# A change to a kernel

A Trainium2 kernel in raw Bass. Each change is traced through the code before it is run; then its result is given, and at the end why.

## The inputs

From the reference program:

~~~python
D_MODEL = 2048
BATCH = 1
SEQ = 256
DEPTH = 1
CHUNK = 64
N_MIXERS = 4
CONV_KERNEL = 31
LN_EPS = 1e-5
RWKV_HEAD_DIM = 64
RWKV_HEADS = D_MODEL // RWKV_HEAD_DIM
DECAY_LORA = 96
AAA_LORA = 96
GATE_LORA = 256
GN_EPS = 64e-5
SHORT_KERNEL = 3
FOX_HEAD_DIM = 128
FOX_HEADS = D_MODEL // FOX_HEAD_DIM
Q_BLOCK = 128
D_FF = 4 * D_MODEL
RMS_EPS = 1e-6
HEAD_DIM = 128
N_GDN_HEADS = 8
N_MOBA_HEADS = 8
GDN_WIDTH = N_GDN_HEADS * HEAD_DIM
MOBA_WIDTH = N_MOBA_HEADS * HEAD_DIM
MIX_WIDTH = GDN_WIDTH + MOBA_WIDTH
IN_PROJ_WIDTH = 4 * GDN_WIDTH + 2 * N_GDN_HEADS + 3 * MOBA_WIDTH
GDN_CONV = 4
GDN_CHUNK = 64
MOBA_BLOCK = 256
MOBA_TOPK = 3
MOBA_Q_CHUNK = 64
REL_BUCKETS = 32
REL_MAX_DIST = 128
MEM_LEN = 256
N_XATTN_HEADS = 4
XATTN_WIDTH = N_XATTN_HEADS * HEAD_DIM
D_FF_2 = 5632
FFN_CONV = 3
EPS = 1e-6
NEG = -1e30
_drawn_inputs = setup_inputs
def setup_inputs(seed=0):
    out = dict(first_inputs(seed))
    for name, value in second_inputs(seed + 1).items():
        if name != "x":
            out[name + "_2"] = value
    return out
def setup_inputs(seed=0):
    import zlib
    import numpy as np
    out = dict(_drawn_inputs(seed))
    spreads = {}
    factors = {'norm1_g': 3.925,
     'norm2_g': 2.963,
     'cc_b_in': 3.185,
     'cc_ln_g': 3.297,
     'cc_ln_b': 3.362,
     'mix_norm_g_2': 3.254,
     'gdn_norm_g_2': 8.0,
     'moba_norm_g_2': 4.376,
     'xattn_norm_g_2': 8.0,
     'mem_norm_g_2': 8.0,
     'ffn_norm_g_2': 12.363,
     'ffn_conv_b_2': 18.167,
     'final_norm_g_2': 7.895}
    for name, (base, spread) in spreads.items():
        noise = np.random.default_rng([zlib.crc32(name.encode()), seed]).standard_normal(out[name].shape)
        drawn = base * np.exp(spread * noise) if base else spread * noise
        out[name] = __import__('jax').numpy.asarray(drawn.astype(out[name].dtype))
    for name, factor in factors.items():
        out[name] = (out[name] * factor).astype(out[name].dtype)
    return out
~~~

## The kernel

This version passes the check below. Parts that the changes do not touch are left out, as marked.

~~~python
from contextlib import ExitStack
import numpy as np
import concourse.bass as bass
from concourse import mybir
F32 = mybir.dt.float32
F32R = mybir.dt.float32r
ALU = mybir.AluOpType
ACT = mybir.ActivationFunctionType
AX = mybir.AxisListType
P = 128
T = 256
TT = T // P
D = 2048
KT = D // P
COLS = 512
CT = COLS // P
# ... lines 17 to 29 left out
CHUNK = 64
# ... lines 31 to 39 left out
def rel_buckets(distance):
    max_exact = BUCKETS // 2
    nf = np.maximum(distance, 1).astype(np.float32)
# ... lines 43 to 49 stand in the diff
    same = (i // CHUNK) == (j // CHUNK)
    out = {
        "identity": i == j,
        "ones": np.ones((P, P), bool),
        "cumsum": same & (i <= j),
        "same_chunk": same,
# ... lines 56 to 66 stand in the diff
    hot = (rel_buckets(np.maximum(distance, 0))[None, :] == np.arange(BUCKETS)[:, None]).astype(np.float32)
    neg = np.where(distance >= 0, 0, NEG).astype(np.float32)
    return hot, np.broadcast_to(neg, (NM, BIAS_W)).copy()
# ... lines 70 to 75 left out
    at, n = {}, 0
    for name, tiles in VECTORS:
        at[name] = n
        n += tiles
    for name, tiles, taps in FILTERS:
        at[name] = n
# ... lines 82 to 84 left out
class Signal:
    def __init__(self, handle, step=1):
        self.handle, self.step, self.count, self.values, self.rehearsing = handle, step, 0, {}, True
    def mark(self, *key):
        self.count += self.step
        if key:
            self.values[key] = self.count
        return self.handle, self.step
    def note(self, *key):
        self.values[key] = self.count
    def at(self, *key):
        if self.rehearsing:
            return self.handle, self.values.get(key, 1)
        return self.handle, self.values[key]
# ... lines 99 to 106 left out
        before = self.holder.get(i)
        self.holder[i], self.place[key] = key, i
        return self.buffers[i], self.given.get(before, [])
    def at(self, *key):
        return self.buffers[self.place.get(key, 0)]
    def give(self, key, *signals):
        self.given[key] = [s.last() for s in signals]
class Threads:
# ... lines 115 to 120 left out
    def step(self):
        for work in list(self.live):
# ... lines 123 to 139 left out
    def __init__(self, hi, lo, both=None):
        self.hi, self.lo, self.both = hi, lo, both
# ... lines 142 to 164 left out
STRIP = P // CT
EARLY = KT // SLOT_K * 2
WARM = 5
WIDE_K = SLOT_K * COLS // PAIR
class Kernel:
    def __init__(self, nc, stack, dram):
        self.nc, self.stack, self.dram = nc, stack, dram
        self.signals = []
        self.pe_done, self.act_done, self.dve_done, self.pool_done = (
            self.new_signal(n) for n in ("pe_done", "act_done", "dve_done", "pool_done"))
# ... lines 175 to 183 left out
        self.rings = [self.acc, self.bank, self.sq, self.tmp, self.gate, self.glu, self.ffn_pad, self.ffn_gate] = [
            Ring(b) for b in (self.acc_buf, self.bank_buf, self.sq_buf, self.tmp_buf, self.gate_buf, self.glu_buf,
                              self.ffn_pad_buf, self.ffn_gate_buf)]
        self.rewind()
    def new_signal(self, name, step=1):
        self.signals.append(Signal(self.stack.enter_context(self.nc.semaphore(name)), step))
# ... lines 190 to 192 left out
    def psum(self, name, shape):
        return self.stack.enter_context(self.nc.psum_tensor(name, shape, F32))[:]
    def col(self, name, i, n=1):
# ... lines 196 to 201 stand in the diff
            self.normed = self.sbuf("h_plain", [P, KT, T], F32, early)
        self.h = side_by_side(self.sbuf("h_operand", [P, KT, 2, T], F32R))
        self.mem_k = self.sbuf("mem_k", [P, NX, T])
# ... lines 205 to 212 left out
        self.sq_buf = [self.sbuf("squares", [P, CT, T])]
        self.tmp_buf = [self.sbuf(f"scratch{i}", [P, CT, T]) for i in range(2)]
        self.square_sum = [b.rearrange("p k t -> p (k t)") for b in self.tmp_buf]
        rows = self.sbuf("rows", [P, 2, T])
        self.row = {norm: rows[:, i % 2, :] for i, norm in enumerate(NORMS)}
        self.double_gain = self.sbuf("double_gain", [P, KT])
        self.mask = self.sbuf("masks", [P, len(MASKS), P])
# ... lines 220 to 236 left out
        first, second = (b.rearrange("p k t -> p (k t)") for b in self.tmp_buf)
# ... lines 238 to 259 left out
        by_token = lambda x: x.rearrange("p k t -> p (k t)").rearrange("p (t h n) -> p t h n", t=TT, h=CT)
        self.v_beta = self.o = [by_token(x[:, 3]) for x in self.inputs]
        self.z_tok = [by_token(z) for z in self.z]
# ... lines 263 to 272 stand in the diff
        self.cross_q = self.inputs[0][:, 0]
        self.cross_e = [x.rearrange("p k t -> p (k t)") for x in (*(self.inputs[1][:, 1 + i] for i in range(3)), self.inputs[0][:, 1])]
# ... lines 275 to 292 left out
    def plan(self):
        d = self.dram
        self.parts, self.slots, self.on_pool, self.order = [], {}, [], {}
        def product(key, name, col, pool, k0=0, n=D):
            first = len(self.parts)
# ... lines 298 to 301 left out
        def wide(key, name, col, k0=0, n=D, in_turn=False):
            steps, rows = [], range(k0, k0 + n, WIDE_K * P)
# ... lines 304 to 310 left out
        for b in range(D // PAIR):
            first = len(self.parts)
# ... lines 313 to 356 left out
def by_head(bank):
    return bank.rearrange("p (h n) -> p h n", h=CT)
def four(mask):
    return mask.unsqueeze(1).broadcast_to([P, CT, P])
def cut(t):
    return slice(t * P, (t + 1) * P)
# ... lines 363 to 383 left out
def act_hi(k, act, i):
# ... lines 385 to 389 left out
    act.activation(k.w_hi[i % SPLIT], raw_of(k, i), ACT.Copy).then_inc(*k.act_done.mark("w_hi", i))
def dve_lo(k, dve, i):
# ... lines 392 to 394 left out
    dve.tensor_tensor(k.w_lo[i % SPLIT], raw_of(k, i), k.w_hi[i % SPLIT].bitcast(F32), ALU.subtract).then_inc(
        *k.dve_done.mark("w_lo", i))
def pool_lo(k, pool, i):
# ... lines 398 to 400 left out
    pool.tensor_tensor(k.w_lo[i % SPLIT], k.w_raw[i % RAW], k.w_hi[i % SPLIT].bitcast(F32), ALU.subtract).then_inc(
        *k.pool_done.mark("w_lo", i))
def pe_product(k, pe, key, x, ready, tokens_out=False, k_tiles=range(KT), held=None, opening=True, closing=True,
# ... lines 404 to 410 left out
    for s, i in enumerate(k.slots[key]):
        hi, lo = k.w_hi[i % SPLIT], k.w_lo[i % SPLIT]
        pe.wait_ge(*k.lo_done(i))
        for part in range(TT if tokens_out else CT):
            for kk in range(SLOT_K):
# ... lines 416 to 428 left out
                for j, (stationary, moving) in enumerate(triples):
                    first = opening and n_k == 0 and j == 0
# ... lines 431 to 436 left out
def pe_plain_product(k, pe, key, x, ready, tokens_out=False, every=CT):
# ... lines 438 to 440 left out
    for s, i in enumerate(k.slots[key]):
        w = k.w_raw[i % RAW]
        pe.wait_ge(*k.w_landed[i % RAW].at(i))
        for part in range(TT if tokens_out else CT):
            for kk in range(SLOT_K):
# ... lines 446 to 449 left out
                first, final = kt == 0, kt == KT - 1
# ... lines 451 to 502 left out
    sums = psum.rearrange("p (k a t) -> p k a t", a=2, t=T)
    return sums[:, :, 0, :], sums[:, :, 1, :]
def act_first_row(k, act, out, key, half):
    act.wait_ge(*k.pe_done.at(*key, half))
    act.activation(out, two_rows(k.acc.at(*key, half))[0], ACT.Copy).then_inc(*k.act_done.mark("first row", *key, half))
def dve_second_row(k, dve, out, key, half):
    dve.wait_ge(*k.act_done.at("first row", *key, half))
    dve.tensor_tensor(out, out, two_rows(k.acc.at(*key, half))[1], ALU.add).then_inc(*k.dve_done.mark("rows added", *key, half))
    k.acc.give((*key, half), k.dve_done)
def dve_wide_residual(k, dve, key, b, half, before):
# ... lines 513 to 516 left out
    for n, row in enumerate(two_rows(k.acc.at(*key, half))):
        if n:
            dve.wait_ge(*k.dve_done.last())
        dve.tensor_tensor(x, x, row, ALU.add).then_inc(*k.dve_done.mark("added", *key, half))
# ... lines 521 to 538 left out
def act_part(k, act, x, g, n, src, made, name):
    act.wait_ge(*made)
    act.activation(x.hi[:, g * CT:g * CT + n, :], src, ACT.Copy).then_inc(*k.act_done.mark("hi", name, g))
def dve_part(k, dve, x, g, n, src, name):
    hi = x.hi[:, g * CT:g * CT + n, :]
    dve.wait_ge(*k.act_done.at("hi", name, g))
    dve.tensor_tensor(x.lo[:, g * CT:g * CT + n, :], src, hi.bitcast(F32), ALU.subtract).then_inc(
        *k.dve_done.mark("lo", name, g))
def act_pair(k, act, x, n, src, made, name):
    act.wait_ge(*made)
    act.activation(x.hi[:, n * PT:(n + 1) * PT, :], src, ACT.Copy).then_inc(*k.act_done.mark("hi", name, n))
def dve_pair(k, dve, x, n, src, name):
    hi = x.hi[:, n * PT:(n + 1) * PT, :]
    dve.wait_ge(*k.act_done.at("hi", name, n))
    dve.tensor_tensor(x.lo[:, n * PT:(n + 1) * PT, :], src, hi.bitcast(F32), ALU.subtract).then_inc(*k.dve_done.mark("lo", name, n))
def act_squares(k, act, name, g, src, made, gain=None, into=0):
# ... lines 555 to 580 left out
            dve.tensor_tensor(out[:, 0:n], out[:, 0:n], out[:, n:2 * n], ALU.add).then_inc(*k.dve_done.mark("sums", name))
def pe_total(k, pe, norm):
    bank, free = k.bank.take("total", norm)
# ... lines 584 to 600 left out
        done = dve.scalar_tensor_tensor(out=out[:, t, :], in0=src[:, t, :], scalar=k.col(gain, g * CT + t), in1=k.row[norm],
                                        op0=ALU.mult, op1=ALU.mult)
# ... lines 603 to 622 left out
def dve_residual(k, dve, key, b, acc, before, bias=None):
# ... lines 624 to 629 left out
        done = dve.tensor_tensor(x, x, y, ALU.add)
# ... lines 631 to 636 left out
def tiles_of(b, half):
    first = b * CT + (half or 0) * PT
# ... lines 639 to 644 left out
        done = act.activation(x.hi[:, n, :], k.x[:, n, :], ACT.Copy, scale=gain_column(k, gain, n))
# ... lines 646 to 650 left out
        done = dve.scalar_tensor_tensor(out=x.lo[:, n, :], in0=k.x[:, n, :], scalar=gain_column(k, gain, n),
                                        in1=x.hi[:, n, :].bitcast(F32), op0=ALU.mult, op1=ALU.subtract)
# ... lines 653 to 658 left out
def dve_prepare_then_squares(k, dve, norm, b, gain, x):
    def work():
# ... lines 661 to 673 left out
        tiles = slice(n * PT, (n + 1) * PT)
# ... lines 675 to 682 left out
        tiles = slice(g * CT, (g + 1) * CT)
# ... lines 684 to 691 left out
    bank, free = k.bank.take("total", norm)
# ... lines 693 to 708 left out
def pe_conformer(k, pe):
# ... lines 710 to 715 left out
        bank, free = k.bank.take("mem column")
# ... lines 717 to 725 left out
        bank, free = k.bank.take("bias rows")
# ... lines 727 to 733 left out
    def add_to_mean(b):
        bank = k.bank.at("mean")
        pe.wait_ge(*k.dve_done.at("u", b))
        pe.wait_ge(*k.dve_done.at("u", b + 1))
        for n in range(CT):
            t, rows = b * PT + n, slice(n * STRIP, (n + 1) * STRIP)
# ... lines 740 to 758 left out
        bank, free = k.bank.take("variance")
# ... lines 760 to 783 left out
def act_conformer(k, act):
# ... lines 785 to 826 left out
        columns = k.bank.at("mem column")[:, 0:T].rearrange("p (t n) -> p t n", t=TT)[:, :, 0]
# ... lines 828 to 830 left out
    def gates(b):
# ... lines 832 to 840 left out
        for t in range(PT):
            src = psum[:, t * T:(t + 1) * T] if b else g[:, t, :]
# ... lines 843 to 898 left out
def dve_conformer(k, dve):
    dve.memset(k.mean, 0.0).then_inc(*k.dve_done.mark("zeros"))
    for bank in k.bank_buf:
# ... lines 902 to 922 left out
    def convolve(b):
        src = k.glu.at(b)
# ... lines 925 to 1016 left out
    def low(b):
# ... lines 1018 to 1020 left out
        dve.tensor_tensor(k.conv_operand.lo[:, part, :], k.u[:, part, :], hi, ALU.subtract).then_inc(
# ... lines 1022 to 1029 left out
    dve.wait_ge(*k.bias_stored.at("one row"))
    def add(b):
        before = [k.act_done.at("squares", "norm1", b), k.x_landed[PT * b].at(0), k.x_landed[PT * b + 1].at(0)]
# ... lines 1033 to 1092 left out
def dve_mlp(k, dve):
    def scale(c, b, half):
# ... lines 1095 to 1097 left out
        dve.wait_ge(*k.dve_done.at("rows added", "w1", c, b, half))
# ... lines 1099 to 1108 left out
    def add(c, b, half):
        before = [k.dve_done.at("added", "w2", c - 1, b, half)] if c else [k.act_done.at("squares", "norm2", b)]
# ... lines 1111 to 1127 left out
    bank, free = k.bank.take("total", "mix_norm")
# ... lines 1129 to 1132 left out
        done = pe.matmul(bank[:, n * T:(n + 1) * T], k.m("ones"), k.square_sum[n][:, 0:T], start=True, stop=True)
# ... lines 1134 to 1155 left out
    dve.tensor_tensor(r2, r2, r1, ALU.mult).then_inc(*k.dve_done.mark("row", "mix_norm"))
# ... lines 1157 to 1164 left out
def pe_gates(k, pe):
# ... lines 1166 to 1168 left out
    bank, free = k.bank.take("token column")
# ... lines 1170 to 1173 left out
        done = pe.transpose(bank[:, cut(t)], k.row["mix_norm"][:, cut(t)], k.m("identity"))
    done.then_inc(*k.pe_done.mark("token column"))
    yield
    bank, free = k.bank.take("b and a")
    for f in free:
        pe.wait_ge(*f)
    pe.wait_ge(*k.pool_done.at("w_ba padded"))
# ... lines 1181 to 1190 left out
    bank, free = k.bank.take("b and a turned")
    for f in free:
        pe.wait_ge(*f)
    pe.wait_ge(*k.act_done.at("b and a rows"))
    for t in range(TT):
        done = pe.transpose(bank[:, t * n:(t + 1) * n], k.ba_rows[:, cut(t)], k.m("identity")[0:n, 0:n])
# ... lines 1197 to 1201 left out
    bank, free = k.bank.take("sums of g")
# ... lines 1203 to 1211 left out
    for odd, at in ((0, bank[:, NCH * NG:]), (1, ends)):
# ... lines 1213 to 1217 left out
def act_gates(k, act):
    n = 2 * NG
    act.wait_ge(*k.landed["w_ba"].at(0))
    act.activation(k.w_ba_hi[:, 0:KT * n], k.w_ba, ACT.Copy).then_inc(*k.act_done.mark("w_ba_hi"))
    act.wait_ge(*k.landed["heads"].at(0))
# ... lines 1223 to 1227 left out
    columns = k.bank.at("token column")[:, 0:T].rearrange("p (t n) -> p t n", t=TT)[:, :, 0]
    act.activation(k.token_col, columns, ACT.Copy).then_inc(*k.act_done.mark("token column"))
# ... lines 1230 to 1232 left out
    act.activation(k.ba_rows, k.bank.at("b and a")[0:n, 0:T], ACT.Copy).then_inc(*k.act_done.mark("b and a rows"))
# ... lines 1234 to 1250 left out
    act.activation(ab, ab, ACT.Ln, bias=k.m("ones")[:, 0:1]).then_inc(*k.act_done.mark("softplus log"))
# ... lines 1252 to 1256 left out
    for odd, src in ((0, k.bank.at("sums of g")[:, NCH * NG:]), (1, k.bank.at("ends of odd chunks"))):
        act.activation(k.ends[:, :, odd, :], src[:, 0:TT * NG].rearrange("p (t n) -> p t n", t=TT), ACT.Exp).then_inc(
# ... lines 1259 to 1264 left out
def dve_gates(k, dve):
# ... lines 1266 to 1268 left out
    dve.tensor_tensor(k.w_ba_lo[:, 0:KT * n], k.w_ba, k.w_ba_hi[:, 0:KT * n].bitcast(F32), ALU.subtract).then_inc(
# ... lines 1270 to 1274 left out
    dve.wait_ge(*k.landed["heads"].at(0))
    dve.tensor_tensor(e, k.ba[:, :, NG:2 * NG], wide(k.dt_bias), ALU.add).then_inc(*k.dve_done.mark("a plus bias"))
    dve.wait_ge(*k.act_done.at("beta exp"))
    dve.tensor_scalar(k.beta, k.beta, 1.0, None, ALU.add).then_inc(*k.dve_done.mark())
# ... lines 1279 to 1281 left out
    dve.scalar_tensor_tensor(out=sp, in0=e, scalar=0.0, in1=ab, op0=ALU.max, op1=ALU.add).then_inc(*k.dve_done.mark())
# ... lines 1283 to 1289 left out
    bank = k.bank.at("sums of g")
# ... lines 1291 to 1295 left out
    dve.wait_ge(*k.dve_done.last())
    dve.tensor_tensor(k.k_decay, whole, k.cum, ALU.subtract).then_inc(*k.dve_done.mark("k_decay log"))
# ... lines 1298 to 1312 stand in the diff
            pe.wait_ge(*f)
        return bank
    yield
    bank = open_bank("sums of squares", g)
    for n, name in enumerate("qk"):
        pe.wait_ge(*k.act_done.at("squares", name, g))
        for h in heads:
            done = pe.matmul(bank[h * STRIP:(h + 1) * STRIP, n * T:(n + 1) * T], k.m("ones")[:, 0:STRIP], k.qk_squares[n][:, h, :],
# ... lines 1321 to 1323 left out
    bank = open_bank("sums turned", g)
    pe.wait_ge(*k.act_done.at("rows of sums", g))
    for n in range(2 * TT):
        done = pe.transpose(bank[:, cut(n)], k.sums_by_row[:, cut(n)], k.m("identity"))
    done.then_inc(*k.pe_done.mark("sums turned", g))
    yield
    for t in range(TT):
        bank = open_bank("rows", g, t)
# ... lines 1332 to 1334 left out
        done.then_inc(*k.pe_done.mark("rows", g, t))
    yield
    for t in range(TT):
        bank = open_bank("kk", g, t)
        for h, r in in_halves:
            keys = kt[:, h, cut(t)][:, r]
            done = pe.matmul(by_head(bank)[r, h, r], keys, keys, start=True, stop=True)
        done.then_inc(*k.pe_done.mark("kk", g, t))
        bank = open_bank("qk", g, t)
        for h, r in in_halves:
            done = pe.matmul(by_head(bank)[r, h, r], qt[:, h, cut(t)][:, r], kt[:, h, cut(t)][:, r], start=True, stop=True)
# ... lines 1346 to 1356 stand in the diff
            done = pe.transpose(bank[:, cut(h)], k.qk_t[t][:, h, :], k.m("identity"))
        done.then_inc(*k.pe_done.mark("qk turned", g, t))
        yield
    for t in range(TT):
        bank = open_bank("k turned", g, t)
        for h in heads:
# ... lines 1363 to 1394 stand in the diff
        done.then_inc(*k.pe_done.mark("v", g, t))
        bank = open_bank("w", g, t)
        pe.wait_ge(*k.act_done.at("kb", g, t))
        for h in heads:
            done = pe.matmul(bank[:, cut(h)], k.kb[:, t, h, :], k.u_t[t][:, h, :], start=True, stop=True)
        done.then_inc(*k.pe_done.mark("w", g, t))
    yield
    def carried(c):
        t, r, bank = c // TT, half_of(c), open_bank("carried", g, c)
# ... lines 1404 to 1409 left out
        bank = k.bank.at("inter", g, t) if c == 3 else open_bank("inter", g, t)
# ... lines 1411 to 1421 left out
        bank = open_bank("grown", g, c)
# ... lines 1423 to 1430 left out
    def intra(t):
        bank = open_bank("intra", g, t)
        pe.wait_ge(*k.dve_done.at("v new", g, 2 * t + 1))
        pe.wait_ge(*k.act_done.at("qk turned", g, t))
# ... lines 1435 to 1454 left out
def act_delta(k, act, g):
    heads = range(CT)
# ... lines 1457 to 1465 left out
    act.activation(k.sums_by_row, k.bank.at("sums of squares", g), ACT.Copy).then_inc(*k.act_done.mark("rows of sums", g))
    k.bank.give(("sums of squares", g), k.act_done)
    act.wait_ge(*k.dve_done.at("g"))
    for t in range(TT):
        for h in heads:
            c = g * CT + h
            act.activation(k.u_t[t][:, h, :], k.m("cumsum"), ACT.Copy, scale=k.g[:, t, c:c + 1]).then_inc(
                *k.act_done.mark("g by column", g, t))
    yield
    bank = k.bank.at("sums turned", g).rearrange("p (n t h r) -> p n t h r", n=2, t=TT, h=CT)
# ... lines 1476 to 1483 left out
    for t in range(TT):
        d = k.decay[t]
        act.wait_ge(*k.dve_done.at("decay log", g, t))
        for h in heads:
            act.activation(d[:, h, :], d[:, h, :], ACT.Exp, bias=k.cum[:, t, g * CT + h:g * CT + h + 1]).then_inc(
                *k.act_done.mark("decay", g, t))
    yield
# ... lines 1491 to 1499 stand in the diff
        yield
    for t in range(TT):
        bank = k.bank.at("k turned", g, t)
        act.wait_ge(*k.pe_done.at("k turned", g, t))
        act.wait_ge(*k.dve_done.at("factors", g))
        for h in heads:
            c = g * CT + h
            act.activation(k.kb[:, t, h, :], bank[:, cut(h)], ACT.Copy, scale=k.beta_decay[:, t, c:c + 1]).then_inc(
                *k.act_done.mark("kb", g, t))
        for h in heads:
            c = g * CT + h
            act.activation(k.kd[:, t, h, :], bank[:, cut(h)], ACT.Copy, scale=k.k_decay[:, t, c:c + 1]).then_inc(
                *k.act_done.mark("kd", g, t))
# ... lines 1513 to 1524 stand in the diff
        act.wait_ge(*k.pe_done.at("v", g, t))
        act.activation(k.a[t], by_head(k.bank.at("v", g, t)), ACT.Copy).then_inc(*k.act_done.mark("v", g, t))
        k.bank.give(("v", g, t), k.act_done)
        act.wait_ge(*k.pe_done.at("w", g, t))
        act.activation(k.a_t[t], by_head(k.bank.at("w", g, t)), ACT.Copy).then_inc(*k.act_done.mark("w", g, t))
        k.bank.give(("w", g, t), k.act_done)
    yield
    def inter(t):
        bank, rows = k.bank.at("inter", g, t), slice(0, P) if t else slice(CHUNK, P)
        act.wait_ge(*k.pe_done.at("inter", g, 2 * t + 1))
        for h in heads:
            c = g * CT + h
            act.activation(k.o[g][rows, t, h, :], bank[rows, cut(h)], ACT.Copy, scale=k.grown[rows, t, c:c + 1]).then_inc(
# ... lines 1538 to 1548 left out
    for t in range(TT):
        act.wait_ge(*k.dve_done.at("o", g, t))
        for h in heads:
            c = g * CT + h
            act.activation(k.decay[t][:, h, :], k.o[g][:, t, h, :], ACT.Square, accum_out=k.o_small[:, 0, t, c:c + 1]).then_inc(
# ... lines 1554 to 1559 left out
    act.activation(root, root, ACT.Exp, scale=-0.5).then_inc(*k.act_done.mark("o roots", g))
    yield
    yield
# ... lines 1563 to 1574 stand in the diff
    dve.wait_ge(*k.act_done.at("logs", g))
    dve.tensor_scalar(k.half_log[:, :, hs], k.logs[:, 1, :, hs], 0.5, None, ALU.mult).then_inc(*k.dve_done.mark("half log", g))
    unit_q, unit_k = k.unit[:, 0, :, hs], k.unit[:, 1, :, hs]
    dve.wait_ge(*k.dve_done.at("half log", g))
    for t in range(TT):
        dve.wait_ge(*k.act_done.at("g by column", g, t))
        for h in heads:
            c = g * CT + h
            u = k.u_t[t][:, h, :]
            done = dve.scalar_tensor_tensor(out=u, in0=k.m("identity"), scalar=k.half_log[:, t, c:c + 1], in1=u, op0=ALU.mult,
# ... lines 1585 to 1593 left out
    for t in range(TT):
        dve.wait_ge(*k.pe_done.at("rows", g, t))
        dve.tensor_tensor(k.decay[t], four(k.m("causal_neg")), by_head(k.bank.at("rows", g, t)), ALU.subtract).then_inc(
# ... lines 1597 to 1599 left out
    for t in range(TT):
        bank = k.bank.at("kk", g, t)
        dve.wait_ge(*k.pe_done.at("kk", g, t))
        dve.wait_ge(*k.pe_done.at("sums turned", g))
        dve.wait_ge(*k.act_done.at("decay", g, t))
        for h in heads:
            c = g * CT + h
            done = dve.scalar_tensor_tensor(out=k.a[t][:, h, :], in0=bank[:, cut(h)], scalar=k.beta_unit[:, t, c:c + 1],
                                            in1=k.decay[t][:, h, :], op0=ALU.mult, op1=ALU.mult)
        done.then_inc(*k.dve_done.mark("a", g, t))
        k.bank.give(("kk", g, t), k.dve_done)
# ... lines 1611 to 1643 stand in the diff
        t, r = c // TT, half_of(c)
        v = k.a[t]
        dve.wait_ge(*k.pe_done.at("carried", g, c))
        dve.wait_ge(*k.act_done.at("v", g, t))
        dve.tensor_tensor(v[r], v[r], by_head(k.bank.at("carried", g, c))[r], ALU.subtract).then_inc(*k.dve_done.mark("v new", g, c))
        k.bank.give(("carried", g, c), k.dve_done)
    def grow(c):
        t, bank = c // TT, k.bank.at("grown", g, c)
        dve.wait_ge(*k.pe_done.at("grown", g, c))
        if c == 0:
            dve.tensor_copy(state_of(k, c), by_head(bank)).then_inc(*k.dve_done.mark("state", g, c))
# ... lines 1655 to 1662 left out
    def out(t):
        o, bank = k.o[g][:, t], by_head(k.bank.at("intra", g, t))
        dve.wait_ge(*k.pe_done.at("intra", g, t))
        dve.wait_ge(*k.act_done.at("inter", g, t))
        if t == 0:
            first, rest = slice(0, CHUNK), slice(CHUNK, P)
            dve.tensor_copy(o[first], bank[first]).then_inc(*k.dve_done.mark())
            dve.tensor_tensor(o[rest], o[rest], bank[rest], ALU.add).then_inc(*k.dve_done.mark("o", g, t))
        else:
            dve.tensor_tensor(o, o, bank, ALU.add).then_inc(*k.dve_done.mark("o", g, t))
# ... lines 1673 to 1697 left out
    for t in range(TT):
        factor = k.o_small[:, 0, t, hs].unsqueeze(2).broadcast_to([P, CT, HD])
        done = dve.tensor_tensor(k.o[g][:, t], k.o[g][:, t], factor, ALU.mult)
    done.then_inc(*k.dve_done.mark("normed o", g))
    yield
    yield
# ... lines 1704 to 1716 stand in the diff
def pe_turn(k, pe, name, g, src, ready):
    for half in range(2):
        bank, free = k.bank.take(name, g, half)
# ... lines 1720 to 1722 left out
        for n in range(CT):
            h, t = half * 2 + n // TT, n % TT
            done = pe.transpose(bank[:, cut(n)], src(t, h), k.m("identity"))
# ... lines 1726 to 1732 left out
def pe_moba(k, pe, h):
# ... lines 1734 to 1736 left out
    blocks = [(0, 0, 0), (1, 0, P), (1, 1, 2 * P)]
    def open_bank(*key):
        bank, free = k.bank.take(*key)
        for f in free:
            pe.wait_ge(*f)
        return bank
    bank = open_bank("moba", "scores", h)
# ... lines 1744 to 1746 left out
        done = pe.matmul(bank[:, t * P:t * P + (t + 1) * P], q[:, cut(t)], keys[:, 0:(t + 1) * P], start=True, stop=True)
# ... lines 1748 to 1751 left out
    bank = open_bank("moba", "turned", h)
    pe.wait_ge(*k.act_done.at("moba", "exp", h))
    for i, (t, n, at) in enumerate(blocks):
        done = pe.transpose(bank[:, cut(i)], e[:, at:at + P], k.m("identity"))
    done.then_inc(*k.pe_done.mark("moba", "turned", h))
    yield
    bank = open_bank("moba", "out", h)
    pe.wait_ge(*k.act_done.at("moba", "turned", h))
    pe.wait_ge(*k.act_done.at("moba", 4 + g))
    for i, (t, n, at) in enumerate(blocks):
        done = pe.matmul(bank[:, cut(t)], p_t[:, cut(i)], k.v_own[:, n, own], start=n == 0, stop=n == t)
    done.then_inc(*k.pe_done.mark("moba", "out", h))
    yield
def act_moba(k, act, h):
# ... lines 1766 to 1776 left out
    act.activation(p_t[:, 0:3 * P], k.bank.at("moba", "turned", h)[:, 0:3 * P], ACT.Copy).then_inc(*k.act_done.mark("moba", "turned", h))
    k.bank.give(("moba", "turned", h), k.act_done)
    yield
    bank = k.bank.at("moba", "out", h)
    act.wait_ge(*k.pe_done.at("moba", "out", h))
    act.activation(k.mq[g][:, h % CT, :], bank[:, 0:T], ACT.Copy).then_inc(*k.act_done.mark())
    for t in range(TT):
        act.activation(e[:, cut(t)], bank[:, cut(t)], ACT.Square, accum_out=small[:, 2, t:t + 1]).then_inc(
# ... lines 1785 to 1787 left out
def dve_moba(k, dve, h):
    e, small, bias = k.moba_e[h % 3][:, 0:512], k.moba_small[:, h], k.bias_sb[:, h, :]
    src = k.bank.at("moba", "scores", h)
# ... lines 1791 to 1796 left out
    for t in range(TT):
        seg = slice(t * P, t * P + (t + 1) * P)
        dve.scalar_tensor_tensor(out=e[:, seg], in0=src[:, seg], scalar=HD ** -0.5, in1=bias[:, (1 - t) * P:T], op0=ALU.mult,
                                 op1=ALU.add).then_inc(*k.dve_done.mark("moba", "biased", h))
# ... lines 1801 to 1828 left out
def dve_moba_norm(k, dve, g):
# ... lines 1830 to 1834 left out
    dve.scalar_tensor_tensor(out=root, in0=root, scalar=HD * 1e-6, in1=squares, op0=ALU.mult, op1=ALU.add).then_inc(
        *k.dve_done.mark("moba sums", g))
    dve.wait_ge(*k.act_done.at("moba roots", g))
    rows = k.mq[g].rearrange("p h (t n) -> p (h t) n", t=TT)
    factor = root.rearrange("p h t -> p (h t)").unsqueeze(2).broadcast_to([P, CT * TT, HD])
    dve.tensor_tensor(rows, rows, factor, ALU.mult).then_inc(*k.dve_done.mark("moba normed", g))
# ... lines 1841 to 1845 left out
def in_turn(heads, depth, then=None):
    waiting, live = list(heads), []
# ... lines 1848 to 1868 left out
    yield from counted(in_turn([head(h) for h in range(CT)], 3))
    yield from counted(norm(0))
    yield from counted(idle(max(0, SECOND_HEADS_AT - steps)))
    yield from counted(in_turn([head(h) for h in range(CT, NM)], 3, norm(1)))
# ... lines 1873 to 1909 left out
def act_mixer(k, act):
    d = k.dram
    def start():
# ... lines 1913 to 1916 left out
        act.dma_start(k.dt_bias, d["dt_bias"].partition_broadcast(P)).then_inc(*k.landed["heads"].mark(0))
        act.dma_start(k.a_log, d["a_log"].partition_broadcast(P)).then_inc(*k.landed["heads"].mark(0))
# ... lines 1919 to 1941 left out
    def copy_tokens(b):
# ... lines 1943 to 1945 left out
        for t in range(TT):
            act.activation(half[:, t, :], psum[:, t * COLS:(t + 1) * COLS], ACT.Copy, scale=k.token_col[:, t:t + 1]).then_inc(
# ... lines 1948 to 1982 left out
def dve_mixer(k, dve):
# ... lines 1984 to 1987 left out
    def taps(g, part, out):
        for j in range(GDN_K):
            for t in range(CT):
                w = k.col("gdn_conv_w_2", (part * NG + g * CT + t) * GDN_K + j)
                tap = k.pad[:, t, j:j + T]
                if j == 0:
                    dve.wait_ge(*k.dve_done.at("padded", g, part))
                    if t == 0 and g == 0 and part == 0:
                        dve.wait_ge(*k.pool_done.at("pad zeros"))
# ... lines 1997 to 2025 left out
    def add(b):
# ... lines 2027 to 2044 left out
def pool_mixer(k, pool):
    pool_wide_product(k, pool, ("w2", N_MLP - 1, CT - 1))
    def zeros():
        pool.wait_ge(*k.pe_done.at("w2", N_MLP - 1, CT - 1))
        pool.wait_ge(*k.dve_done.at("mlp over"))
        pool.wait_ge(*k.landed["more masks"].at(0))
        pool.memset(k.pad[:, :, 0:GDN_K - 1], 0.0).then_inc(*k.pool_done.mark("pad zeros"))
        for w in (k.w_ba_hi, k.w_ba_lo):
            pool.memset(w[:, KT * 2 * NG:].bitcast(F32), 0.0).then_inc(*k.pool_done.mark("w_ba padded"))
# ... lines 2054 to 2063 left out
def pe_cross(k, pe):
    def open_bank(*key):
        bank, free = k.bank.take(*key)
        for f in free:
            pe.wait_ge(*f)
        return bank
    def scores(h):
        bank = open_bank("cross", "scores", h)
# ... lines 2072 to 2076 left out
        bank = open_bank("cross", "turned", h)
# ... lines 2078 to 2084 left out
        bank = open_bank("cross", "out", h)
# ... lines 2086 to 2096 left out
        bank = open_bank("cross column")
# ... lines 2098 to 2147 left out
        columns = k.bank.at("cross column")[:, 0:T].rearrange("p (t n) -> p t n", t=TT)[:, :, 0]
        act.activation(k.cross_col, columns, ACT.Copy, scale=HD ** -0.5).then_inc(*k.act_done.mark("cross column"))
# ... lines 2150 to 2182 left out
def dve_cross(k, dve):
# ... lines 2184 to 2191 left out
    def maxima(h):
        src, neg_max = k.bank.at("cross", "scores", h), k.cross_small[:, h, 0, :]
# ... lines 2194 to 2202 left out
    def shares(h):
        e, total, inv = k.cross_e[h], k.cross_small[:, h, 1, :], k.cross_small[:, h, 2, :]
# ... lines 2205 to 2267 left out
    bank, free = k.bank.take("total", "final2")
# ... lines 2269 to 2275 left out
        done = pe.matmul(bank[:, 0:T], k.m("ones"), k.tmp_buf[1][:, t, :], start=False, stop=t == CT - 1, skip_group_check=True)
# ... lines 2277 to 2340 left out
def dve_ffn(k, dve):
# ... lines 2342 to 2382 left out
    def add(p, b, half):
# ... lines 2384 to 2407 left out
    for n in range(KT // PT):
        pair = k.x[:, n * PT:(n + 1) * PT, :]
# ... lines 2410 to 2509 left out
~~~

## The check

Each version is built for the chip and then run in the instruction-level simulator with its race detector on. The run must end, and the outputs must be finite and agree with the reference within bounds. A version can fail by a data race, a semaphore race, a deadlock, NaN or inf, wrong values, a read of memory that it has not written, or a refusal by the build. The simulator fills memory that was never written with NaN and refuses most reads of bytes that still belong to an earlier tile.

## Change 1, to the kernel above

~~~diff
--- before.py
+++ after.py
@@ -43,7 +43,9 @@
     large = max_exact + (np.log(nf / np.float32(max_exact)) / np.float32(np.log(128 / max_exact))
                          * np.float32(BUCKETS - max_exact)).astype(np.int32)
     return np.where(distance < max_exact, distance, np.minimum(large, BUCKETS - 1))
-MASKS = ["identity", "ones", "cumsum", "same_chunk", "causal_neg", "merge1"] + [f"merge{n}_t" for n in range(1, 7)]
+BLOCK = 32
+MASKS = ["identity", "ones", "cumsum", "same_chunk", "causal_neg", "blocks_1", "blocks_2"]
+BLOCK_MASKS = ["identity", "merge1"] + [f"merge{n}_t" for n in range(1, 6)]
 BIAS_W = 384
 def masks():
     i, j = np.arange(P)[:, None], np.arange(P)[None, :]
@@ -56,11 +58,14 @@
     }
     out = {k: v.astype(np.float32) for k, v in out.items()}
     out["causal_neg"] = np.where(same & (i >= j), 0, NEG).astype(np.float32)
-    for n in range(1, 7):
+    i, j = i[:BLOCK], j[:, :BLOCK]
+    blocks = [i == j]
+    for n in range(1, 6):
         m = ((i >> n) == (j >> n)) & (((i >> (n - 1)) & 1) == 1) & (((j >> (n - 1)) & 1) == 0)
-        if n == 1:
-            out["merge1"] = m.astype(np.float32)
-        out[f"merge{n}_t"] = m.T.astype(np.float32)
+        blocks += [m, m.T] if n == 1 else [m.T]
+    blocks = np.concatenate(blocks + [np.zeros((BLOCK, BLOCK), bool)], axis=1).astype(np.float32)
+    for n in range(2):
+        out[f"blocks_{n + 1}"] = np.tile(blocks[:, n * P:(n + 1) * P], (P // BLOCK, 1))
     return np.stack([out[k] for k in MASKS], axis=1)
 def bucket_rows():
     distance = 255 - np.arange(BIAS_W)
@@ -196,6 +201,10 @@
         return self.cols[:, COL[name] + i:COL[name] + i + n]
     def m(self, name):
         return self.mask[:, MASKS.index(name), :]
+    def block_mask(self, name):
+        n = BLOCK_MASKS.index(name)
+        at = n * BLOCK % P
+        return self.m(f"blocks_{n * BLOCK // P + 1}")[:, at:at + BLOCK]
     def buffers(self):
         self.x = self.sbuf("x_residual", [P, KT, T])
         with ExitStack() as early:
@@ -263,10 +272,13 @@
         self.mq, self.mk = self.q_t, self.k_t
         self.decay, self.a, self.a_t, self.u_t, self.qk_t = ([self.work[:, n, t] for t in range(TT)] for n in range(5))
         flat = lambda n: self.work[:, n].rearrange("p t h n -> p (t h n)")
+        by_block = lambda x: x.rearrange("p (s t h n) -> p s t h n", t=TT, h=CT, n=BLOCK)
+        self.inv_u = by_block(flat(0)[:, 0:CT * P])
+        self.y = by_block(flat(0)[:, CT * P:CT * P + CT * P // 2])
         self.sums_by_row = flat(1)[:, 0:2 * T]
         self.qk_squares = [flat(n).rearrange("p (h t) -> p h t", h=CT) for n in (1, 2)]
-        off = self.sq_buf[0].rearrange("p k t -> p (k t)").rearrange("p (t h n) -> p t h n", t=TT, h=CT)
-        self.off = [off[:, t] for t in range(TT)]
+        off = self.sq_buf[0].rearrange("p k t -> p (k t)")
+        self.a_blocks, self.off = by_block(off[:, 0:CT * P]), by_block(off[:, CT * P:CT * P + CT * P // 2])
         self.kb, self.kd = (by_token(b) for b in self.tmp_buf)
         self.bias_sb = self.work[:, 0:2].rearrange("p a t h n -> p (a t h n)").rearrange("p (h j) -> p h j", h=NM)
         self.moba_e = [flat(2), flat(3), flat(4)]
@@ -1298,15 +1310,23 @@
     k.bank.give(("sums of g",), k.dve_done)
     yield
 LEVELS = range(2, 7)
+BLOCKS = [slice(i * BLOCK, (i + 1) * BLOCK) for i in range(P // BLOCK)]
 HALVES = [slice(0, CHUNK), slice(CHUNK, P)]
 def state_of(k, c):
     return k.u_t[0] if c % 2 else k.state
+def by_block(bank):
+    return bank.rearrange("p (s t h n) -> p s t h n", s=2, t=TT, h=CT)
+def in_all(mask, n):
+    return mask.unsqueeze(1).broadcast_to([P, n, BLOCK])
 def half_of(c):
     return slice((c % TT) * CHUNK, (c % TT + 1) * CHUNK)
 def pe_delta(k, pe, g):
     qt, kt, vb = k.q_t[g], k.k_t[g], k.v_beta[g]
     heads = range(CT)
     in_halves = [(h, r) for h in heads for r in HALVES]
+    in_blocks = [(t, h, r) for t in range(TT) for h in heads for r in BLOCKS]
+    pairs = [(BLOCKS[0], BLOCKS[1]), (BLOCKS[2], BLOCKS[3])]
+    in_pairs = [(t, h, *pair) for t in range(TT) for h in heads for pair in pairs]
     def open_bank(*key):
         bank, free = k.bank.take(*key)
         for f in free:
@@ -1346,11 +1366,18 @@
         done.then_inc(*k.pe_done.mark("qk", g, t))
         yield
     for t in range(TT):
-        bank = open_bank("a turned", g, t)
-        pe.wait_ge(*k.dve_done.at("a", g, t))
-        for h in heads:
-            done = pe.transpose(bank[:, cut(h)], k.a[t][:, h, :], k.m("identity"))
-        done.then_inc(*k.pe_done.mark("a turned", g, t))
+        if t:
+            bank = by_block(open_bank("a turned", g))
+            pe.wait_ge(*k.dve_done.at("a", g, 0))
+            pe.wait_ge(*k.dve_done.at("a", g, 1))
+            for j, h, r in in_blocks:
+                done = pe.matmul(bank[r, 0, j, h, :], k.a[j][r, h, r], k.m("identity")[r, r], start=True, stop=True)
+            done.then_inc(*k.pe_done.mark("a turned", g))
+            bank = by_block(open_bank("a across", g))
+            for j, h, first, second in in_pairs:
+                done = pe.matmul(bank[first, 1, j, h, :], k.a[j][second, h, first], k.m("identity")[second, second], start=True,
+                                 stop=True)
+            done.then_inc(*k.pe_done.mark("a across", g))
         bank = open_bank("qk turned", g, t)
         pe.wait_ge(*k.dve_done.at("qk", g, t))
         for h in heads:
@@ -1363,32 +1390,37 @@
             done = pe.transpose(bank[:, cut(h)], kt[:, h, cut(t)], k.m("identity"))
         done.then_inc(*k.pe_done.mark("k turned", g, t))
     yield
+    inv_u, y = k.inv_u, k.y[:, 0]
     for n in LEVELS:
-        for t in range(TT):
-            bank = open_bank("y", g, n, t)
-            pe.wait_ge(*k.pool_done.at("off", g, n, t))
-            pe.wait_ge(*k.dve_done.at("inv", g, n - 1, t))
-            for h, r in in_halves:
-                done = pe.matmul(by_head(bank)[r, h, r], k.off[t][r, h, r], k.decay[t][r, h, r], start=True, stop=True)
-            done.then_inc(*k.pe_done.mark("y", g, n, t))
-        yield
-        for t in range(TT):
-            u, y = k.u_t[t], k.a[t]
-            pe.wait_ge(*k.act_done.at("y", g, n, t))
-            pe.wait_ge(*k.dve_done.at("u", g, n - 1, t))
-            if n < 6:
-                bank = open_bank("inv step", g, n, t)
-                for h, r in in_halves:
-                    done = pe.matmul(by_head(bank)[r, h, r], u[r, h, r], y[r, h, r], start=True, stop=True)
-                done.then_inc(*k.pe_done.mark("inv step", g, n, t))
-            bank = open_bank("u step", g, n, t)
-            for h, r in in_halves:
-                done = pe.matmul(by_head(bank)[r, h, r], y[r, h, r], u[r, h, r], start=True, stop=True)
-            done.then_inc(*k.pe_done.mark("u step", g, n, t))
+        bank = by_block(open_bank("y", g, n))
+        pe.wait_ge(*k.dve_done.at("inv", g, n - 1))
+        if n < 6:
+            pe.wait_ge(*k.pool_done.at("off", g, n))
+            for t, h, r in in_blocks:
+                done = pe.matmul(bank[r, 0, t, h, :], k.off[r, 0, t, h, :], inv_u[r, 0, t, h, :], start=True, stop=True)
+        else:
+            pe.wait_ge(*k.act_done.at("a across", g))
+            for t, h, first, second in in_pairs:
+                done = pe.matmul(bank[second, 0, t, h, :], k.a_blocks[first, 1, t, h, :], inv_u[first, 0, t, h, :], start=True,
+                                 stop=True)
+        done.then_inc(*k.pe_done.mark("y", g, n))
+        yield
+        bank = by_block(open_bank("step", g, n))
+        pe.wait_ge(*k.act_done.at("y", g, n))
+        pe.wait_ge(*k.dve_done.at("u", g, n - 1))
+        if n < 6:
+            for t, h, r in in_blocks:
+                pe.matmul(bank[r, 0, t, h, :], inv_u[r, 1, t, h, :], y[r, t, h, :], start=True, stop=True)
+            for t, h, r in in_blocks:
+                done = pe.matmul(bank[r, 1, t, h, :], y[r, t, h, :], inv_u[r, 1, t, h, :], start=True, stop=True)
+        else:
+            for t, h, first, second in in_pairs:
+                done = pe.matmul(bank[first, 1, t, h, :], y[second, t, h, :], k.u_t[t][second, h, second], start=True, stop=True)
+        done.then_inc(*k.pe_done.mark("step", g, n))
         yield
     for t in range(TT):
         bank = open_bank("v", g, t)
-        pe.wait_ge(*k.dve_done.at("u", g, 6, t))
+        pe.wait_ge(*k.dve_done.at("u", g, 6))
         pe.wait_ge(*k.act_done.at("v turned", g))
         for h in heads:
             done = pe.matmul(bank[:, cut(h)], k.u_t[t][:, h, :], vb[:, t, h, :], start=True, stop=True)
@@ -1491,9 +1523,15 @@
     yield
     yield
     for t in range(TT):
-        act.wait_ge(*k.pe_done.at("a turned", g, t))
-        act.activation(k.a_t[t], by_head(k.bank.at("a turned", g, t)), ACT.Copy).then_inc(*k.act_done.mark("a turned", g, t))
-        k.bank.give(("a turned", g, t), k.act_done)
+        if t:
+            act.wait_ge(*k.pe_done.at("a turned", g))
+            act.activation(k.a_blocks[:, 0], by_block(k.bank.at("a turned", g))[:, 0], ACT.Copy).then_inc(
+                *k.act_done.mark("a turned", g))
+            k.bank.give(("a turned", g), k.act_done)
+            act.wait_ge(*k.pe_done.at("a across", g))
+            act.activation(k.a_blocks[:, 1], by_block(k.bank.at("a across", g))[:, 1], ACT.Copy).then_inc(
+                *k.act_done.mark("a across", g))
+            k.bank.give(("a across", g), k.act_done)
         act.wait_ge(*k.pe_done.at("qk turned", g, t))
         act.activation(k.qk_t[t], by_head(k.bank.at("qk turned", g, t)), ACT.Copy).then_inc(*k.act_done.mark("qk turned", g, t))
         k.bank.give(("qk turned", g, t), k.act_done)
@@ -1513,12 +1551,11 @@
         k.bank.give(("k turned", g, t), k.act_done)
     yield
     for n in LEVELS:
-        for t in range(TT):
-            act.wait_ge(*k.pe_done.at("y", g, n, t))
-            if n > 2:
-                act.wait_ge(*k.pe_done.at("u step", g, n - 1, t))
-            act.activation(k.a[t], by_head(k.bank.at("y", g, n, t)), ACT.Copy).then_inc(*k.act_done.mark("y", g, n, t))
-            k.bank.give(("y", g, n, t), k.act_done)
+        act.wait_ge(*k.pe_done.at("y", g, n))
+        if n > 2:
+            act.wait_ge(*k.pe_done.at("step", g, n - 1))
+        act.activation(k.y, by_block(k.bank.at("y", g, n))[:, 0:1], ACT.Copy).then_inc(*k.act_done.mark("y", g, n))
+        k.bank.give(("y", g, n), k.act_done)
         yield
         yield
     for t in range(TT):
@@ -1563,12 +1600,6 @@
 def dve_delta(k, dve, g):
     heads = range(CT)
     hs = slice(g * CT, (g + 1) * CT)
-    def first(t, src, mask, out, name):
-        dve.wait_ge(*k.dve_done.at("qk", g, t))
-        dve.tensor_tensor(out[t], src[t], four(k.m(mask)), ALU.mult).then_inc(*k.dve_done.mark("one below", name, g, t))
-        dve.wait_ge(*k.dve_done.at("one below", name, g, t))
-        dve.scalar_tensor_tensor(out=out[t], in0=out[t], scalar=-1.0, in1=four(k.m("identity")), op0=ALU.mult, op1=ALU.add).then_inc(
-            *k.dve_done.mark(name, g, 1, t))
     yield
     yield
     dve.wait_ge(*k.act_done.at("gates"))
@@ -1611,33 +1642,43 @@
         dve.wait_ge(*k.pe_done.at("qk", g, t))
         dve.tensor_tensor(k.qk_t[t], by_head(k.bank.at("qk", g, t)), k.decay[t], ALU.mult).then_inc(*k.dve_done.mark("qk", g, t))
         k.bank.give(("qk", g, t), k.dve_done)
-        if t:
-            first(0, k.a, "merge1", k.decay, "inv")
-        yield
-    first(1, k.a, "merge1", k.decay, "inv")
-    yield
-    dve.wait_ge(*k.act_done.at("a turned", g, 0))
-    first(0, k.a_t, "merge1_t", k.u_t, "u")
-    yield
-    dve.wait_ge(*k.act_done.at("a turned", g, 1))
-    first(1, k.a_t, "merge1_t", k.u_t, "u")
+        yield
+    inv, u = (k.inv_u[:, n] for n in range(2))
+    flat = lambda x: x.rearrange("p t h n -> p (t h) n")
+    a, u_full = k.work[:, 1], k.work[:, 3]
+    dve.wait_ge(*k.dve_done.at("qk", g, 1))
+    for r in BLOCKS:
+        mask = k.block_mask("merge1")[r].unsqueeze(1).unsqueeze(1).broadcast_to([BLOCK, TT, CT, BLOCK])
+        dve.tensor_tensor(inv[r], a[r, :, :, r], mask, ALU.mult).then_inc(*k.dve_done.mark("one below", "inv", g))
+    yield
+    yield
+    dve.wait_ge(*k.act_done.at("a turned", g))
+    dve.tensor_tensor(flat(u), flat(k.a_blocks[:, 0]), in_all(k.block_mask("merge1_t"), TT * CT), ALU.mult).then_inc(
+        *k.dve_done.mark("one below", "u", g))
+    dve.wait_ge(*k.dve_done.at("one below", "u", g))
+    both = k.inv_u.rearrange("p s t h n -> p (s t h) n")
+    dve.scalar_tensor_tensor(out=both, in0=both, scalar=-1.0, in1=in_all(k.block_mask("identity"), 2 * TT * CT), op0=ALU.mult,
+                             op1=ALU.add).then_inc(*k.dve_done.mark("u", g, 1))
+    k.dve_done.note("inv", g, 1)
     yield
     for n in LEVELS:
         yield
-        for t in range(TT):
-            inv, u = k.decay[t], k.u_t[t]
-            if n < 6:
-                dve.wait_ge(*k.pe_done.at("inv step", g, n, t))
-                dve.wait_ge(*k.dve_done.at("inv", g, n - 1, t))
-                dve.tensor_tensor(inv, inv, by_head(k.bank.at("inv step", g, n, t)), ALU.subtract).then_inc(
-                    *k.dve_done.mark("inv", g, n, t))
-                k.bank.give(("inv step", g, n, t), k.dve_done)
-            dve.wait_ge(*k.pe_done.at("u step", g, n, t))
-            dve.wait_ge(*k.dve_done.at("u", g, n - 1, t))
-            for r in HALVES:
-                dve.tensor_tensor(u[r, :, r], u[r, :, r], by_head(k.bank.at("u step", g, n, t))[r, :, r], ALU.subtract).then_inc(
-                    *k.dve_done.mark("u", g, n, t))
-            k.bank.give(("u step", g, n, t), k.dve_done)
+        bank = by_block(k.bank.at("step", g, n))
+        dve.wait_ge(*k.pe_done.at("step", g, n))
+        dve.wait_ge(*k.dve_done.at("u", g, n - 1))
+        if n < 5:
+            dve.tensor_tensor(k.inv_u, k.inv_u, bank, ALU.subtract).then_inc(*k.dve_done.mark("u", g, n))
+            k.dve_done.note("inv", g, n)
+        elif n == 5:
+            dve.tensor_tensor(inv, inv, bank[:, 0], ALU.subtract).then_inc(*k.dve_done.mark("inv", g, n))
+            dve.wait_ge(*k.pool_done.at("u zeros", g))
+            for r in BLOCKS:
+                dve.tensor_tensor(u_full[r, :, :, r], u[r], bank[r, 1], ALU.subtract).then_inc(*k.dve_done.mark("u", g, n))
+        else:
+            for first, second in ((BLOCKS[0], BLOCKS[1]), (BLOCKS[2], BLOCKS[3])):
+                dve.tensor_scalar(u_full[first, :, :, second], bank[first, 1], -1.0, None, ALU.mult).then_inc(
+                    *k.dve_done.mark("u", g, n))
+        k.bank.give(("step", g, n), k.dve_done)
         yield
     yield
     def v_new(c):
@@ -1704,13 +1745,16 @@
 def pool_delta(k, pool, g):
     yield from idle(7)
     for n in LEVELS:
-        for t in range(TT):
-            pool.wait_ge(*k.act_done.at("a turned", g, t))
+        if n == 2:
+            pool.wait_ge(*k.pe_done.at("rows", g, TT - 1))
+            pool.memset(k.work[:, 3], 0.0).then_inc(*k.pool_done.mark("u zeros", g))
+            pool.wait_ge(*k.act_done.at("a turned", g))
+        if n < 6:
             if n > 2:
-                pool.wait_ge(*k.pe_done.at("y", g, n - 1, t))
-            elif g:
-                pool.wait_ge(*k.pe_done.at("y", 0, 6, t))
-            pool.tensor_tensor(k.off[t], k.a_t[t], four(k.m(f"merge{n}_t")), ALU.mult).then_inc(*k.pool_done.mark("off", g, n, t))
+                pool.wait_ge(*k.pe_done.at("y", g, n - 1))
+            flat = lambda x: x.rearrange("p t h n -> p (t h) n")
+            pool.tensor_tensor(flat(k.off[:, 0]), flat(k.a_blocks[:, 0]), in_all(k.block_mask(f"merge{n}_t"), TT * CT),
+                               ALU.mult).then_inc(*k.pool_done.mark("off", g, n))
         yield
         yield
     yield from idle(DELTA_STEPS - 17)
~~~

### Trace

1. Hunks in order.
 - Masks: `MASKS` goes from 12 to 7 names; seven 32×32 block masks are packed into `blocks_1` and `blocks_2`.
 - `block_mask`: returns a 32-column view.
 - `buffers`: `inv_u` (columns 0:512) and `y` (512:768) lie over `decay`; `a_blocks` and `off` lie over `sq_buf`.
 - Helpers: `BLOCKS`, `by_block`, `in_all`.
 - `pe_delta`: "a turned" becomes 32×32 products, "a across" is new, and levels use one "y" and one "step" bank.
 - `act_delta`: copies into `a_blocks` and `k.y`.
 - `dve_delta`: `first` is removed; `inv_u` is updated jointly; `u_full` is filled at n=5 and n=6.
 - `pool_delta`: memset of `work[:, 3]`, and `off` for n<6 only.

2. Mask packing. `blocks` is I, then m and m.T for n=1, then m.T for n=2..5: seven, plus one zero block, so 8×32 = 256 columns. `BLOCK_MASKS` lists identity, merge1, merge1_t to merge5_t in that order. "merge2_t" is index 3, mask 1, columns 96:128. "merge5_t" is index 6, `6*32//128+1 = 2`, at 192 % 128 = 64. `np.tile(..., (4, 1))` repeats rows over four quadrants, so `[r]` gives the same block in each. The loader of `mask` is left out; its buffer is sized by `len(MASKS)`.

3. Shapes. `flat(0)` has 2·4·128 = 1024 columns. `inv_u` is 512 = 2·2·4·32 and `y` is 256 = 1·2·4·32. The `sq_buf` row is CT·T = 1024, so 512 + 256 fits. A bank of 512 columns splits the same way; every matmul stays inside one 2 KiB bank.

4. Does the blockwise inversion compute the same matrix?
 - "a turned": stationary `a[r,h,r]`, moving identity, gives the transposed diagonal block.
 - "a across": stationary `a[second, h, first]` gives A21ᵀ on the partitions of `first`.
 - n=2..5: `off` is the masked transpose, so y = A_off·inv. The steps are uᵀy = inv·y and yᵀu, both subtracted.
 - n=5 merges 16s into 32s, finishing the diagonal blocks.
 - n=6: stationary `a_blocks[first, 1]`, moving `inv_u[first, 0]`, gives A21·inv11 at `bank[second]`. The step is yᵀ·`u_t[second, second]` = inv11ᵀ·A21ᵀ·inv22ᵀ, written with factor -1.0 at `u_full[first, :, :, second]`.
 That is the upper-right block of the transposed inverse of a 64-row chunk. The values agree.

5. Operand legality on TensorE. Stationary and moving start on the same partitions in every product (r, `first` or `second`), at 0/32/64/96. The Trainium skill's TensorE page takes row tile from the operands and column tile from the output, at those four starts. Could row tiles collide in PSUM? Block r writes quadrant r. In the pair products second→first or first→second is one to one, so no two row tiles write one bank × quadrant; the PSUM page measured a collision there and found different quadrants clean. Every product has start=True and stop=True, with nothing accumulated across products, so clearing `has_written` loses nothing.

6. Partly written banks. "a across" writes only quadrants 0 and 2 in slot 1, and y at n=6 only quadrants 1 and 3, while ACT copies all 128 partitions. Is that a NaN? Old "y" copied whole banks of which only half the columns in each half were written, so reading stale columns is not new, but stale quadrants are. `dve_conformer` opens a loop `for bank in k.bank_buf:` beside a memset of zeros, its body being left out; later tenants in view are finite. The stale part is consumed by nothing: level 6 reads `a_blocks[first, 1]` and `y[second]` only. PE's earlier bank writes precede the awaited PE count, so the stale read is ordered too.

7. Overwriting `decay`. `inv` lands in `decay[0]` and `y` in `decay[1]`. The last decay readers are DVE's "a" and "qk" products; `dve.wait_ge(*k.dve_done.at("qk", g, 1))` precedes the first `inv` write, and its count covers both t. ACT's first `k.y` write waits for PE "y", which waits for "inv" g,1, noted after that. Closed.

8. Inside the levels. Trip n=2: PE waits "inv" 1 and "off" 2, ACT copies y, PE waits "y" and "u" 1, DVE subtracts `inv_u` and notes "inv" 2 at the same count. At n=3 ACT waits "step" 2 before overwriting `k.y`, and Pool waits "y" 2 before overwriting `off`. At n=5 "inv" is marked first, then four "u" marks; of these PE y 6 needs only "inv" 5, while step 6 waits for the last "u" 5. At n=6 DVE writes blocks disjoint from those PE read, after "step" 6. `v` waits "u" 6. All hold.

9. The memset of `work[:, 3]`. Does it hit live `u_t`? `u_t` feeds "rows"; Pool waits `k.pe_done.at("rows", g, TT - 1)`. In the printed order PE takes nothing from `u_t` between "rows" and step 6. Is the fill done before use? DVE waits "u zeros" before its first write at n=5, and PE sees it through "u". `state_of` uses `u_t[0]` only after that. The previous group's state readers are ahead of the "g by column" writes, whose guards are partly left out and unchanged.

10. Second group, `sq_buf`. The old wait on "y", 0, 6 is gone. For g=1, ACT writes `a_blocks` after PE "a turned" 1, whose count follows PE y 6 of group 0, given that the shared `k.a` is refilled only after group 0 used it as v. Pool's first `off` of g=1 waits for ACT "a turned" 1, so it is behind the same point. Pool's read at n=5 precedes PE y 5. DVE's read precedes PE steps. Closed.

11. `k.a` is no longer overwritten by y. Its readers are PE's turned and across products and DVE's `inv`; ACT's write of v follows PE "v", hence "u" 6. Under its own name `a_t` is written only by "w", before it is read under that name.

12. DVE operands. Each subtract takes one PSUM input; `mask[r]`, `a[r]` and `inv[r]` share a start quadrant, so the different-quadrant hang of the VectorE page does not arise. Could `k.inv_u` minus `bank`, four free dims against a three-dim tensor_tensor layout, be refused? Both are contiguous in 512 elements and collapse to one dim; whether the builder collapses them is not shown. The mask form of three free dims fits. Pool touches SBUF only.

13. Bank turnover and pace. The t=1 step opens three banks instead of two, the t=0 step one; the level steps once opened four and now one. Every take has a matching give ("a turned", "a across", "y", "step"). DVE keeps five yields from "qk" to the levels and Pool keeps two per level, so no thread drifts. PE and ACT handle the new keys in the same order, so no cycle appears.

14. Weighing. No certain fault was found. The riskiest new access is the Pool memset over `u_t`, closed by the "rows" wait before it and the "u zeros" wait after it. The remaining doubts are the collapse of contiguous dims in step 12 and the omitted mask loader. The forecast is a pass.

Verdict before the run: it passes the check (chance of passing: 82 in 100).

### Result

The version passed the check.

## Why change 1 passed

A near version failed with a data race:

~~~text
PsumBankConflict: PSUM bank conflict (core 0): PE WRITE(small2) and the earlier PE WRITE(small2) both use PSUM bank 6, partitions 0-31, and nothing orders them: the earlier instruction is PE instruction #6365 and engine PE is only synchronized with PE instructions through #6276. PSUM collision: two Tensor Engine matmuls from different row tiles (stationary operands at SBUF partitions 0 and 32, tiling mode 32x32) write the same PSUM bank quadrant (partitions 0-31 and 0-31) without ordering. The PE array runs different row tiles of one tiling mode concurrently; on trn2 this is NRT error 1004 (PSUM_COLLISION) at 4 or more fp32 columns per matmul and silently wrong sums at 1-2 columns.
[cut]
~~~

From that version to this one:

~~~diff
--- before.py
+++ after.py
@@ -1372,9 +1372,11 @@
             pe.wait_ge(*k.dve_done.at("a", g, 1))
             for j, h, r in in_blocks:
-                pe.matmul(bank[r, 0, j, h, :], k.a[j][r, h, r], k.m("identity")[r, r], start=True, stop=True)
+                done = pe.matmul(bank[r, 0, j, h, :], k.a[j][r, h, r], k.m("identity")[r, r], start=True, stop=True)
+            done.then_inc(*k.pe_done.mark("a turned", g))
+            bank = by_block(open_bank("a across", g))
             for j, h, first, second in in_pairs:
                 done = pe.matmul(bank[first, 1, j, h, :], k.a[j][second, h, first], k.m("identity")[second, second], start=True,
                                  stop=True)
-            done.then_inc(*k.pe_done.mark("a turned", g))
+            done.then_inc(*k.pe_done.mark("a across", g))
         bank = open_bank("qk turned", g, t)
         pe.wait_ge(*k.dve_done.at("qk", g, t))
@@ -1398,4 +1400,5 @@
                 done = pe.matmul(bank[r, 0, t, h, :], k.off[r, 0, t, h, :], inv_u[r, 0, t, h, :], start=True, stop=True)
         else:
+            pe.wait_ge(*k.act_done.at("a across", g))
             for t, h, first, second in in_pairs:
                 done = pe.matmul(bank[second, 0, t, h, :], k.a_blocks[first, 1, t, h, :], inv_u[first, 0, t, h, :], start=True,
@@ -1523,6 +1526,11 @@
         if t:
             act.wait_ge(*k.pe_done.at("a turned", g))
-            act.activation(k.a_blocks, by_block(k.bank.at("a turned", g)), ACT.Copy).then_inc(*k.act_done.mark("a turned", g))
+            act.activation(k.a_blocks[:, 0], by_block(k.bank.at("a turned", g))[:, 0], ACT.Copy).then_inc(
+                *k.act_done.mark("a turned", g))
             k.bank.give(("a turned", g), k.act_done)
+            act.wait_ge(*k.pe_done.at("a across", g))
+            act.activation(k.a_blocks[:, 1], by_block(k.bank.at("a across", g))[:, 1], ACT.Copy).then_inc(
+                *k.act_done.mark("a across", g))
+            k.bank.give(("a across", g), k.act_done)
         act.wait_ge(*k.pe_done.at("qk turned", g, t))
         act.activation(k.qk_t[t], by_head(k.bank.at("qk turned", g, t)), ACT.Copy).then_inc(*k.act_done.mark("qk turned", g, t))
~~~

The easiest place to break was the turning of `a`. The diagonal products put block r's operands and output on the same 32 partitions, while the products over `in_pairs` read partitions `second` and write `first`. In one bank, quadrant 0 would then be written from row tile 0 by the first loop and from row tile 32 by the second.

The near version did that: both loops filled one bank, with one increment after the second. Its message names bank 6, partitions 0-31, stationary operands at partitions 0 and 32, and nothing ordering them; the pair fits a diagonal product and an across product, which the repair puts in separate banks.

The rule comes from the message and the PSUM page: two row tiles of one tiling mode must not write one bank × quadrant unordered.

What keeps this version right is `bank = by_block(open_bank("a across", g))`, a second take from the bank ring while "a turned" is not yet given back, with its own `k.pe_done.mark("a across", g)`. ACT then copies each slot from its own bank, and `pe.wait_ge(*k.act_done.at("a across", g))` guards the level 6 read. Within each remaining bank a quadrant has one row tile: r to r, `second` to `first`, or `first` to `second`.

On a chip. No chip run of this version is shown, and a pass in the simulator leaves that open.

The trace in hindsight. The forecast was right. Step 5 decided it: one to one products per bank, different quadrants clean; it did not say outright that the separate "a across" bank is what makes this hold. Its "found different quadrants clean" overstates the PSUM page: that measurement paired two different engines, while for TensorE row tiles the page measures only a shared bank × quadrant and quotes AWS against different row tiles accessing one bank at the same time.

Step 13 is false: "the level steps once opened four and now one". The old step phase opened four for n<6 but two at n=6, where "inv step" was skipped; now one.

Step 8's "four "u" marks" recounts correctly, one per entry of `BLOCKS`.

The pass settles for the check the doubts on the `k.inv_u` subtract's dims (step 12), the mask loader (step 2) and the stale quadrants (step 6). Steps 2, 6 and 9 leaned on left-out lines, and step 10 on the refill of `k.a` being ordered.

To carry over. When matmuls are cut into 32×32 tiles, list for each PSUM bank and quadrant the start partition of every stationary operand that writes it; two different starts must not write it unordered: separate banks, or a wait or an explicit drain between them, cure it.
